# A change to a kernel

A Trainium2 kernel in raw Bass. Each change is traced through the code before it is run; then its result is given, and at the end why.

## The inputs

From the reference program:

~~~python
D_MODEL = 1024
BATCH = 1
SEQ = 1024
DEPTH = 2
DEC_BATCH = 8
DEC_SEQ = 1
PAST_LEN = 256
PAGE_SIZE = 128
N_A_LAYERS = DEPTH // 2
N_B_LAYERS = DEPTH - N_A_LAYERS
HG_HEADS = 8
HG_DK = D_MODEL // HG_HEADS
HG_DV = D_MODEL // HG_HEADS
CHUNK = 64
DA_HEADS = 4
DA_HEAD_DIM = D_MODEL // (2 * DA_HEADS)
Q_BLOCK = 128
N_BUCKETS = 32
MAX_DISTANCE = 128
D_FF = ((-(-8 * D_MODEL // 3)) + 255) // 256 * 256
EPS = 1e-6
kernel_name = 'yoco_hgrn2_diffattn_decode_step'
_drawn_inputs = setup_inputs
def setup_inputs(seed: int = 0) -> dict:
    key = jax.random.key(seed)
    ks = jax.random.split(key, 26)
    n_pages = PAST_LEN // PAGE_SIZE
    n_used = DEC_BATCH * n_pages
    n_pool = n_used + max(1, n_used // 4)
    f32 = jnp.float32
    def nrm(k, shape, scale):
        return jax.random.normal(k, shape, f32) * scale
    def gain(k, shape):
        return 1.0 + 0.02 * jax.random.normal(k, shape, f32)
    kv_shape = (n_pool, PAGE_SIZE, DA_HEADS, 2 * DA_HEAD_DIM)
    page_table = jax.random.permutation(ks[5], n_pool)[:n_used].reshape(DEC_BATCH, n_pages).astype(jnp.int32)
    return {
        'x_prompt': nrm(ks[0], (BATCH, SEQ, D_MODEL), 1.0),
        'x_sample': nrm(ks[1], (DEC_BATCH, DEC_SEQ, D_MODEL), 1.0),
        'cache_k': nrm(ks[2], kv_shape, 1.0),
        'cache_v': nrm(ks[3], kv_shape, 1.0),
        'state_hgrn': nrm(ks[4], (N_A_LAYERS, DEC_BATCH, HG_HEADS, HG_DK, HG_DV), 0.3),
        'page_table': page_table,
        'w_in_a': nrm(ks[6], (N_A_LAYERS, D_MODEL, 4 * D_MODEL), D_MODEL ** -0.5),
        'lower_bound': nrm(ks[7], (N_A_LAYERS + 1, D_MODEL), 0.1),
        'gnorm_a': gain(ks[8], (N_A_LAYERS, D_MODEL)),
        'w_out_a': nrm(ks[9], (N_A_LAYERS, D_MODEL, D_MODEL), D_MODEL ** -0.5),
        'w_q_b': nrm(ks[10], (N_B_LAYERS, D_MODEL, D_MODEL), D_MODEL ** -0.5),
        'lambda_q1': nrm(ks[11], (N_B_LAYERS, DA_HEAD_DIM), 0.1),
        'lambda_k1': nrm(ks[12], (N_B_LAYERS, DA_HEAD_DIM), 0.1),
        'lambda_q2': nrm(ks[13], (N_B_LAYERS, DA_HEAD_DIM), 0.1),
        'lambda_k2': nrm(ks[14], (N_B_LAYERS, DA_HEAD_DIM), 0.1),
        'subln_b': gain(ks[15], (N_B_LAYERS, 2 * DA_HEAD_DIM)),
        'w_out_b': nrm(ks[16], (N_B_LAYERS, D_MODEL, D_MODEL), D_MODEL ** -0.5),
        'kv_norm': gain(ks[17], (D_MODEL,)),
        'w_kv': nrm(ks[18], (D_MODEL, 2 * D_MODEL), D_MODEL ** -0.5),
        'rel_bias': nrm(ks[19], (N_BUCKETS, DA_HEADS), 0.5),
        'norm_mix': gain(ks[20], (DEPTH, D_MODEL)),
        'norm_ffn': gain(ks[21], (DEPTH, D_MODEL)),
        'w_gate_up': nrm(ks[22], (DEPTH, D_MODEL, 2 * D_FF), D_MODEL ** -0.5),
        'w_down': nrm(ks[23], (DEPTH, D_FF, D_MODEL), D_FF ** -0.5),
        'norm_final': gain(ks[24], (D_MODEL,)),
    }
def setup_inputs(seed=0):
    import zlib
    import numpy as np
    out = dict(_drawn_inputs(seed))
    spreads = {}
    factors = {'gnorm_a': 4.17,
     'lambda_q2': 64.0,
     'lambda_k2': 29.721,
     'subln_b': 28.805,
     'kv_norm': 2.875,
     'norm_ffn': 2.76,
     'norm_final': 7.886,
     'lambda_q1': 2.81}
    for name, (base, spread) in spreads.items():
        noise = np.random.default_rng([zlib.crc32(name.encode()), seed]).standard_normal(out[name].shape)
        drawn = base * np.exp(spread * noise) if base else spread * noise
        out[name] = __import__('jax').numpy.asarray(drawn.astype(out[name].dtype))
    for name, factor in factors.items():
        out[name] = (out[name] * factor).astype(out[name].dtype)
    return out
~~~

## The kernel

This version passes the check below. Parts that the changes do not touch are left out, as marked.

~~~python
import math
from contextlib import ExitStack
import numpy as np
import concourse.bass as bass
from concourse import mybir
F32 = mybir.dt.float32
F32R = mybir.dt.float32r
BF16 = mybir.dt.bfloat16
I32 = mybir.dt.int32
ALU = mybir.AluOpType
ACT = mybir.ActivationFunctionType
AX = mybir.AxisListType.X
P = 128
D = 1024
C = D // P
SEQ = 1024
NB = SEQ // P
DEC = 8
T = SEQ + DEC
# ... lines 20 to 25 left out
AH = 4
# ... lines 27 to 30 left out
EPS = 1e-6
# ... lines 32 to 52 left out
def build(nc, i, o):
    ctx = ExitStack()
    with ctx:
        base = (nc.sbuf_base + 63) // 64 * 64
        cursor = [base]
        def at(name, shape, dt, offset):
            return nc.alloc_sbuf_tensor_at(name, shape, dt, offset=offset)
        def place(name, shape, dt=F32):
            size = int(np.prod(shape[1:])) * (2 if dt == BF16 else 4)
            t = at(name, shape, dt, cursor[0])
            cursor[0] += (size + 31) // 32 * 32
            return t
        x_at = cursor[0]
        X = place("resid", [P, C, T])
        xh_at = cursor[0]
# ... lines 68 to 73 left out
        WH = [place(f"w_hi{s}", [P, SLAB], F32R) for s in range(2)]
        WL = [place(f"w_lo{s}", [P, SLAB], F32R) for s in range(2)]
        rs_at = cursor[0]
        RS = place("rstd", [P, T])
        ident = place("ident", [P, P])
        ones = place("ones", [P, P])
        CT = place("vectors", [P, 80])
        lbv = place("lower_bound_cols", [P, C])
        oml = place("one_minus_lb", [P, C])
        tmp8 = place("tmp8", [P, 3 * C])
        lam = place("lam", [P, 8])
        epst = place("eps_col", [P, 1])
# ... lines 86 to 91 stand in the diff
        FS = place("f_s", [P, DEC])
        DL = place("chunk_decay", [P, NB])
        PT = place("page_ids", [1, DEC * NPG], I32)
        arena = (cursor[0] + 63) // 64 * 64
        assert arena + 65536 <= nc.sbuf_usable_end, (arena, nc.sbuf_usable_end)
        PS = ctx.enter_context(nc.psum_tensor("ps", [P, 8, 512], F32))
        x_spill = nc.dram_tensor("x_spill", (P, C * T), F32, kind="Internal").ap()
        o_spill = nc.dram_tensor("o_spill", (P, C * T), F32, kind="Internal").ap()
        dist_rows = nc.dram_tensor("dist_rows", (AH, 384), F32, kind="Internal").ap()
        IO_BEFORE = (NB + 1, NB)
        def sem(name):
            return ctx.enter_context(nc.semaphore(name))
# ... lines 104 to 177 left out
        at_s_full = sem("at_s_full")
        at_av_full = sem("at_av_full")
        at_turned = sem("at_turned")
        at_ot_turned = sem("at_ot_turned")
        rel_in = sem("rel_in")
        rel_ready = sem("rel_ready")
        dist_full = sem("dist_full")
        bias_ready = sem("bias_ready")
        at_logits = sem("at_logits")
        at_a = sem("at_a")
# ... lines 188 to 202 stand in the diff
        d_prod = sem("d_prod")
        d_a = sem("d_a")
        d_diag = sem("d_diag")
        d_o = sem("d_o")
# ... lines 207 to 244 left out
        OPENED = 1
# ... lines 246 to 254 left out
        S_K = S_F0 + 3 * NPAIR
        S_V, S_Q, S_WOB, S_F1 = S_K + 4, S_K + 8, S_K + 12, S_K + 16
# ... lines 257 to 276 left out
        S = [part(f"scores{s}", [P, P]) for s in range(2)]
# ... lines 278 to 293 left out
        KT = part("k_feat", [P, C, SEQ])
        VTOK = part("v_rows", [P, NB, D])
        SF = at("kv_chunk", [P, T], F32, x_at)
        TKS = at("k_rows", [P, NB, P], F32, x_at + T * 4)
        TSS = at("kv_rows_sample", [DEC, P], F32, x_at + T * 4 + 4096)
        QA = at("q_all", [P, C, T], F32, x_at)
# ... lines 300 to 307 stand in the diff
        DR = at("dist_vals", [AH, 384], F32, xh_at + 4352)
        KPG = [[at(f"k_page{s}{g}", [P, D], F32, arena + (2 * s + g) * 4096) for g in range(2)] for s in range(2)]
        VPG = [[at(f"v_page{s}{g}", [P, D], F32, arena + (4 + 2 * s + g) * 4096) for g in range(2)] for s in range(2)]
        KPT = [at(f"k_page_feat{g}", [P, C, P], F32, arena + (8 + g) * 4096) for g in range(2)]
# ... lines 312 to 329 left out
        YT = [at(f"y_rows{s}", [P, D], F32, xh_at + s * 4096) for s in range(2)]
        YS = at("y_rows_sample", [DEC, D], F32, xh_at + 8192)
# ... lines 332 to 337 left out
            return NORMS.index(ph)
        def whole_before(ph):
            return C * len([x for x in SCALINGS[:SCALINGS.index(ph)] if x not in ("woa", "wob")])
        def hi_before(ph):
# ... lines 342 to 347 stand in the diff
            eng.drain().then_inc(phase_done, 1)
            eng.wait_ge(phase_done, phases_through(name))
        @block.sync
        def _(sp):
            def slab(n, parts):
                sp.wait_ge(w_split, n + OPENED)
                for dst, src in parts:
                    sp.dma_start(dst, src).then_inc(w_staged, 16)
# ... lines 356 to 365 stand in the diff
                gu = i["w_gate_up"][l].rearrange("(k p) n -> p k n", p=P)
                dn = i["w_down"][l].rearrange("(j k p) n -> j p k n", k=2, p=P)
                def gate_up(n, c):
                    slab(n, [(st8[:, :, u, :], gu[:, :, bass.ds(c * P + u * DFF, P)]) for u in range(2)])
                def down(n, j):
                    slab(n, [(wd_st[:, u:u + 1, :], dn[bass.ds(j, 1), :, u:u + 1, :].squeeze(0))
                             for u in range(2)])
                gate_up(n0, 0)
                gate_up(n0 + 1, 1)
                with sp.Fori(0, NPAIR - 1) as j:
                    gate_up(j * 3 + n0 + 2, j * 2 + 2)
                    gate_up(j * 3 + n0 + 3, j * 2 + 3)
                    down(j * 3 + n0 + 4, j)
                down(n0 + 3 * NPAIR - 1, NPAIR - 1)
            x_rows = i["x_prompt"].rearrange("a (b p) d -> (a b) p d", p=P)
            for b in range(NB):
                sp.dma_start(xs[:, b, :], x_rows[b]).then_inc(chunk_in[b], 16)
            sp.dma_start(xss[:], i["x_sample"].rearrange("b a d -> (b a) d")).then_inc(xs_in, 16)
            with sp.Fori(0, HEADS) as h:
                for s in range(2):
                    slab(h * 2 + s, [(st8[:, :, u, :], w_in[:, :, bass.ds(h * P + (2 * s + u) * D, P)])
                                     for u in range(2)])
            square(S_WOA, 4, i["w_out_a"][0])
# ... lines 389 to 394 stand in the diff
            def pages(cache, dst, signal, j, s):
                for g in range(NPG):
                    pid = sp.value_load(PT[0:1, bass.ds(j * 4 + 2 * s + g, 1)], min_val=0,
                                        max_val=i["cache_k"].shape[0] - 1)
                    sp.dma_start(dst[s][g][:], cache[bass.ds(pid, 1)].squeeze(0)).then_inc(signal[s], 16)
            sp.wait_ge(pt_in, 16)
# ... lines 401 to 404 left out
            with sp.Fori(1, DEC // 2) as j:
                for s in range(2):
                    sp.wait_ge(pg_turned, j * 4 + (2 * s - 2))
                    pages(kc, KPG, k_page_in, j, s)
            with sp.Fori(1, DEC // 2) as j:
# ... lines 410 to 416 stand in the diff
                sp.wait_ge(io_copied[0], IO_BEFORE[0] + b + 1)
                sp.wait_ge(io_copied[1], IO_BEFORE[1] + b + 1)
                sp.dma_start(y_rows[b], YT[b % 2][:]).then_inc(y_out[b % 2], 16)
            sp.wait_ge(io_copied[0], IO_BEFORE[0] + NB + 1)
            sp.dma_start(o["y_sample"].rearrange("b a d -> (b a) d"), YS[:]).then_inc(y_out[0], 16)
            sp.wait_ge(y_out[0], 16 * (NB // 2 + 1))
            sp.wait_ge(y_out[1], 16 * NB // 2)
        @block.gpsimd
        def _(pool):
# ... lines 426 to 449 left out
            g.memset(stat[:], 0.0).then_inc(consts, 1)
            def split(n, s):
                pool.wait_ge(w_staged, n * 32 + 32)
                pool.wait_ge(w_used, n + 1)
                g.tensor_tensor(WH[s][:], WST[:], ones[:, 0:1].to_broadcast([P, SLAB]), ALU.mult).then_inc(w_hi, 1)
                pool.wait_ge(w_hi, n + 1)
                g.tensor_tensor(WL[s][:], WST[:], WH[s][:], ALU.subtract).then_inc(w_split, 1)
            def hg_gate(h):
                pool.wait_ge(hg_on, h)
                pool.wait_ge(hg_g_ready, h)
                g.tensor_tensor(O[:], O[:], G[:], ALU.mult).then_inc(hg_head_done, 1)
            def hg_head(h, first):
# ... lines 462 to 465 left out
                g.tensor_tensor(Q, RAW[:, 0, :], ones[:, 0:1].to_broadcast([P, T]), ALU.mult).then_inc(hg_q_ready, 1)
# ... lines 467 to 471 left out
                g.tensor_tensor(QE[:], Q[:, 0:SEQ], EB[:], ALU.mult).then_inc(hg_qe_ready, 1)
                pool.wait_ge(hg_nl_exp, h + 1)
                pool.wait_ge(hg_k_ready, h + 1)
                g.tensor_tensor(E[:, NL, :], E[:, NL, :], K[:, 0:SEQ], ALU.mult).then_inc(hg_nl_ready, 1)
                pool.wait_ge(hg_fs_ready, h + 1)
                pool.wait_ge(s0_in, h * 16 + 16)
                g.tensor_tensor(S0[:], S0[:], FS[:].unsqueeze(2).to_broadcast([P, DEC, P]), ALU.mult).then_inc(hg_s0f, 1)
# ... lines 479 to 496 left out
        def _(pe):
# ... lines 498 to 527 left out
            def projection(ph, n0, count):
                base = groups_before(ph)
                with pe.Fori(0, count // 2) as j:
                    pe.wait_ge(w_split, j * 2 + n0 + 1 + OPENED)
                    pe.wait_ge(proj_free, j * 12 + (base + 6))
                    first_slab(ph, n0 % 2, proj_full, j * 12 + base + OPENED)
                    pe.wait_ge(w_split, j * 2 + n0 + 2 + OPENED)
                    for m in range(2):
                        for t in range(NT):
                            pe.wait_ge(proj_free, j * 12 + (base + 6 + 3 * m + t + 1))
                            group((n0 + 1) % 2, m, t, 3 * m + t).then_inc(proj_full, 1)
# ... lines 539 to 608 left out
            pe.matmul(PS[:, 6, 0:2], ones[:], lam[:, 6:8], start=True, stop=True).then_inc(lam_full, 1)
# ... lines 610 to 634 left out
            def hg_turn_k(h, c):
                pe.wait_ge(hg_kt_ready, h * 8 + c + OPENED)
                pe.transpose(PS[:, 5, 0:P], E[:, NL, c * P:(c + 1) * P], ident[:]).then_inc(hg_klt_full, 1)
# ... lines 638 to 705 left out
            def kv(ph, n0):
                base, before = groups_before(ph), 0 if ph == "k" else 3 * C
                with pe.Fori(0, 2) as j:
                    for s in range(2):
                        pe.wait_ge(w_split, j * 2 + n0 + s + 1 + OPENED)
                        for m in range(2):
# ... lines 712 to 715 left out
                            for t in range(NT):
# ... lines 717 to 719 left out
                                group((n0 + s) % 2, m, t, t).then_inc(proj_full, 1)
# ... lines 721 to 724 left out
                            for b in range(NB):
                                last = pe.transpose(PS[:, 3 + b // 4, (b % 4) * P:(b % 4 + 1) * P], SF[:, b * P:(b + 1) * P], ident[:])
                                if b % 4 == 3:
                                    last.then_inc(chunk_turned, 1)
                            pe.transpose(PS[0:DEC, 5, 0:P], SF[:, SEQ:T], ident[:]).then_inc(chunk_turned, 1)
# ... lines 730 to 732 left out
            projection("q", S_Q, 4)
            barrier(pe, "q")
            pe.wait_ge(rel_in, 32)
            pe.wait_ge(rel_ready, 1)
# ... lines 737 to 778 stand in the diff
                    pe.wait_ge(k_page_in[s], j * 32 + 32)
                    for g in range(NPG):
                        pe.wait_ge(pg_copied, j * 4 + 2 * s + g + OPENED)
                        for m in range(C):
                            last = pe.transpose(PS[:, m // 4, (m % 4) * P:(m % 4 + 1) * P],
                                                KPG[s][g][:, m * P:(m + 1) * P], ident[:])
                        last.then_inc(pg_turned, 1)
                        pe.wait_ge(pg_copied, j * 4 + 2 * s + g + 1 + OPENED)
                        for m in range(C):
                            col = g * 64 + (m % 2) * 32 + (m // 2) * 8 + s
                            last = pe.matmul(PS[:, 2, bass.ds(j * 2 + col, 1)], KPT[g][:, m, :],
                                             QA[:, m, bass.ds(j * 2 + (SEQ + s), 1)], start=True, stop=True)
# ... lines 791 to 839 left out
        def _(act):
# ... lines 841 to 847 left out
            for name, r, n in rows:
                src = bass.AP(i[name].tensor, 0, [[P, n], [1, P]])
                act.dma_start(RS[r:r + n, 0:P], src).then_inc(vec_in, 16)
            act.dma_start(PT[:], bass.AP(i["page_table"].tensor, 0, [[DEC * NPG, 1], [1, DEC * NPG]])).then_inc(pt_in, 16)
            act.dma_start(c31[:], bass.AP(i["rel_bias"].tensor, (NBUCKET - 1) * AH, [[0, P], [1, AH]])).then_inc(c31_in, 16)
            for b in range(NB):
                act.wait_ge(io_full[0], b + 1)
                a.copy(X[:, 0:4, b * P:(b + 1) * P], PS[:, 0, :].rearrange("p (c n) -> p c n", c=4)).then_inc(io_copied[0], 1)
            act.wait_ge(io_full[0], NB + 1)
            a.copy(X[:, :, SEQ:T], PS[:, 0, 0:64].rearrange("p (c n) -> p c n", c=C)).then_inc(io_copied[0], 1)
            act.wait_ge(lb_diff, 1)
            a.activation(tmp8[:, 0:8], tmp8[:, 0:8], ACT.Exp)
            a.activation(tmp8[:, 16:24], tmp8[:, 16:24], ACT.Exp).then_inc(lb_exp, 1)
            act.wait_ge(lam_full, 1)
            a.activation(lam[:, 0:2], PS[:, 6, 0:2], ACT.Exp).then_inc(lam_exp, 1)
            barrier(act, "loaded")
            def norm(ph):
# ... lines 865 to 867 left out
                a.activation(rs3, PS[:, 0:NT, 0:TS], ACT.Ln, bias=epst[:], scale=1.0 / D).then_inc(norm_ln, 1)
                act.wait_ge(norm_ln, nth(ph) + 1)
                a.activation(RS[:], RS[:], ACT.Exp, scale=-0.5).then_inc(norm_rs, 1)
            def square_projection(ph):
                with act.Fori(0, C) as m:
                    act.wait_ge(proj_free, m * 3 + (groups_before(ph) + 9))
                    a.activation(SQ[:, bass.ds(m, 1), :], X[:, bass.ds(m, 1), :], ACT.Square).then_inc(norm_sq, 1)
            def square_ffn(ph):
                F = 0 if ph == "f0" else 2 * NPAIR
                with act.Fori(0, C) as m:
                    act.wait_ge(ffn_down_free, m * 3 + (F * 12 + 24 * (NPAIR - 1) + 5))
                    a.activation(XH32[:, bass.ds(m, 1), :], X[:, bass.ds(m, 1), :], ACT.Square).then_inc(norm_sq, 1)
            def split_hi(ph):
                for c in range(C):
                    act.wait_ge(whole_ready, whole_before(ph) + c + 1)
                    a.copy(XH[:, c, :], XL32[:, c, :]).then_inc(hi_ready, 1)
            def copy_projection(ph, count, dst):
                base = groups_before(ph)
                with act.Fori(0, count) as n:
                    for q in range(2 * NT):
                        m, t = q // NT, q % NT
                        act.wait_ge(proj_full, n * 6 + (base + q + 1) + OPENED)
                        a.copy(dst[:, bass.ds(n * 2 + m, 1), tile(t)], PS[:, q:q + 1, 0:TS]).then_inc(proj_free, 1)
            for c in range(C):
                a.activation(XH32[:, c, :], X[:, c, :], ACT.Square).then_inc(norm_sq, 1)
# ... lines 893 to 938 left out
            def hg_head(h, first, more):
# ... lines 940 to 951 left out
                a.activation(K, LN1[:], ACT.Exp, scale=-1.0).then_inc(hg_r_ready, 1)
# ... lines 953 to 957 left out
                a.activation(EB[:], B[:], ACT.Exp).then_inc(hg_eb_ready, 1)
                act.wait_ge(hg_nl_diff, h + 1)
                a.activation(E[:, NL, :], E[:, NL, :], ACT.Exp).then_inc(hg_nl_exp, 1)
                act.wait_ge(hg_logf_ready, h + 1)
                a.activation(FS[:], FS[:], ACT.Exp).then_inc(hg_fs_ready, 1)
                for l in range(NL):
# ... lines 964 to 966 left out
                    a.activation(el[:, :, 0, :], el[:, :, 0, :], ACT.Exp, scale=-1.0).then_inc(hg_eexp, 1)
# ... lines 968 to 979 left out
                a.copy(O[:, SEQ:T], PS[:, 6, 0:DEC]).then_inc(hg_o_copied, 1)
                act.wait_ge(hg_s1_ready, h * 8 + 8)
                act.dma_start(state_out[bass.ds(h, 1)].squeeze(0), S0[:]).then_inc(s1_out, 16)
                for c in range(NB):
# ... lines 984 to 988 left out
                    a.copy(O[:, c * P:(c + 1) * P], PS[:, 6, 0:P]).then_inc(hg_o_copied, 1)
# ... lines 990 to 994 left out
                act.dma_start(o["new_state_prompt"][0, 0][bass.ds(h, 1)].squeeze(0), ST[:]).then_inc(hg_state_out, 16)
                act.wait_ge(hg_o_copied, h * 9 + 9 + OPENED)
                a.activation(RS[:], O[:], ACT.Square).then_inc(hg_osq, 1)
# ... lines 998 to 1015 left out
            for c in range(C):
                act.wait_ge(chunk_in[c], 32)
                a.copy(XH[:, c, :], XL32[:, c, :]).then_inc(hi_ready, 1)
# ... lines 1019 to 1022 left out
            def ffn(ph):
                F = 0 if ph == "f0" else 2 * NPAIR
                def chunk(c, par, k, used):
# ... lines 1026 to 1030 left out
                    for t in range(NT):
                        act.wait_ge(ffn_prod, c * 3 + (F * 3 + t + 1))
                        a.copy(HH[par][:, k, tile(t)], HF[:, tile(t)]).then_inc(ffn_hh, 1)
# ... lines 1034 to 1046 left out
            def kv(ph, out_p, out_s):
# ... lines 1048 to 1050 left out
                with act.Fori(0, C) as m:
                    act.wait_ge(chunk_turned, m * 3 + done * 3 * C + OPENED)
                    act.wait_ge(chunk_kept, m + done * C + OPENED)
                    for t in range(NT):
                        act.wait_ge(proj_full, m * 3 + (base + t + 1) + OPENED)
                        a.copy(SF[:, tile(t)], PS[:, t, 0:TS]).then_inc(proj_free, 1)
                    act.wait_ge(proj_free, m * 3 + (base + 9))
                    if ph == "k":
                        a.copy(KT[:, bass.ds(m, 1), :], SF[:, 0:SEQ].unsqueeze(1))
                        a.copy(KS[:, bass.ds(m, 1), :], SF[:, SEQ:T].unsqueeze(1)).then_inc(chunk_kept, 1)
                    else:
                        a.copy(VSF[:, bass.ds(m, 1), :], SF[:, SEQ:T].unsqueeze(1)).then_inc(chunk_kept, 1)
                    act.wait_ge(rows_ready, m * 3 + (done * 3 * C + 3) + OPENED)
                    src = TKS[:] if ph == "k" else VTOK[:, :, bass.ds(m * P, P)]
                    act.dma_start(rows_p[:, :, bass.ds(m * P, P)], src).then_inc(rows_out, 16)
                    act.dma_start(rows_s[:, bass.ds(m * P, P)], TSS[:]).then_inc(rows_out, 16)
# ... lines 1067 to 1072 left out
            copy_projection("q", 4, QA)
            barrier(act, "q")
            act.dma_start(OH[:], i["distance_onehots"]).then_inc(rel_in, 16)
            act.dma_start(RBX[0:NBUCKET, :], i["rel_bias"]).then_inc(rel_in, 16)
            act.wait_ge(dist_ready, 1)
            act.dma_start(dist_rows, DR[:]).then_inc(bias_dma, 16)
# ... lines 1079 to 1126 stand in the diff
            with act.Fori(0, DEC) as b:
                for g in range(NPG):
                    act.wait_ge(pg_turned, b * 2 + g + 1)
                    act.wait_ge(pg_scored, b * 2 + OPENED)
                    for u in range(2):
                        last = a.copy(KPT[g][:, 4 * u:4 * u + 4, :], PS[:, u, :].rearrange("p (m n) -> p m n", m=4))
                    last.then_inc(pg_copied, 1)
            act.wait_ge(pg_scored, DEC * NPG + OPENED)
            a.copy(STS[:], PS[:, 2, 0:P].rearrange("p (g n) -> p g n", g=NPG)).then_inc(d_sts, 1)
            act.wait_ge(d_bias_full, 1)
            a.copy(DB[:], PS[0:64, 4, 0:PAST + 1]).then_inc(d_bias, 1)
            act.wait_ge(d_max, 1)
            a.activation(DLG[:], DLG[:], ACT.Exp, bias=DST[:, 0:1], accum_out=DST[:, 1:2]).then_inc(d_exp, 1)
            act.wait_ge(d_a_full, 1)
            a.copy(DAT[:], PS[:, 5, 0:P].rearrange("p (g n) -> p g n", g=NPG))
            a.copy(DAN[:], PS[:, 6, 0:64]).then_inc(d_at, 1)
            act.wait_ge(d_o, 1)
            a.activation(DSQ[:], DO[:], ACT.Square).then_inc(d_sq, 1)
            act.wait_ge(d_ss_full, 1)
            a.copy(DSQ[:].rearrange("p c b -> p (c b)"), PS[:, 3, 0:64]).then_inc(d_ss, 1)
            act.wait_ge(d_ss_sum, 1)
            a.activation(DRS[:], DRS[:], ACT.Ln, bias=epst[:], scale=1.0 / 256).then_inc(d_ln, 1)
            act.wait_ge(d_ln, 1)
            a.activation(DRS[:], DRS[:], ACT.Exp, scale=-0.5).then_inc(d_rstd, 1)
            barrier(act, "dattn")
            act.dma_start(X[:].rearrange("p c t -> p (c t)"), x_spill).then_inc(x_back, 16)
            for c in range(C):
                a.copy(XH[:, c, :], XL32[:, c, :]).then_inc(hi_ready, 1)
# ... lines 1155 to 1162 left out
            for b in range(NB):
# ... lines 1164 to 1166 left out
                a.copy(YT[b % 2][:, 0:512], PS[:, 4 + b % 2, :]).then_inc(io_copied[0], 1)
            act.wait_ge(ys_full, 1)
            a.copy(YS[:], PS[0:DEC, 0:2, :].rearrange("p u n -> p (u n)")).then_inc(io_copied[0], 1)
        @block.vector
        def _(dve):
# ... lines 1172 to 1183 left out
            v.tensor_tensor(lam[:, 7:8], CT[:, 76:77], CT[:, 77:78], ALU.mult).then_inc(lam_prod, 1)
# ... lines 1185 to 1200 left out
            def sum_chunk(ph, squares, c):
                dve.wait_ge(norm_sq, c + (nth(ph) * C + 1))
                dve.wait_ge(norm_acc, c + (nth(ph) * (C - 1) - 1))
                v.tensor_tensor(squares[:, 0:1, :], squares[:, 0:1, :], squares[:, bass.ds(c, 1), :] , ALU.add).then_inc(norm_acc, 1)
            def scale_split(ph, gain, split=True):
# ... lines 1206 to 1208 left out
                for c in range(C):
                    v.scalar_tensor_tensor(out=XL32[:, c, :], in0=X[:, c, :], scalar=vec(gain)[:, c:c + 1], in1=RS[:],
                                           op0=ALU.mult, op1=ALU.mult).then_inc(whole_ready, 1)
# ... lines 1212 to 1218 left out
            def residual_projection(ph, norm_ph):
                base = groups_before(ph)
                def add_chunk(n, m):
                    for t in range(NT):
                        q = NT * m + t
                        dve.wait_ge(proj_full, n * 6 + (base + q + 1) + OPENED)
                        v.tensor_tensor(X[:, bass.ds(n * 2 + m, 1), tile(t)], X[:, bass.ds(n * 2 + m, 1), tile(t)],
                                        PS[:, q:q + 1, 0:TS], ALU.add).then_inc(proj_free, 1)
# ... lines 1227 to 1237 left out
            def hg_norm(h):
                dve.wait_ge(hg_ors, h)
                v.scalar_tensor_tensor(out=O[:], in0=O[:], scalar=vec(G_GN)[:, bass.ds(h - 1, 1)], in1=RS[:],
                                       op0=ALU.mult, op1=ALU.mult).then_inc(hg_on, 1)
            def hg_mask(h, c):
                dve.wait_ge(hg_p_full, h * 8 + c + 1)
                dve.wait_ge(hg_s_ready, h * 8 + c + OPENED)
                v.tensor_tensor(M[:].rearrange("p l n -> p (l n)"), PS[:, 3:5, :].rearrange("p u n -> p (u n)"),
                                mask[:].rearrange("p l n -> p (l n)"), ALU.mult).then_inc(hg_masked, 1)
            def hg_sum(h, c):
                dve.wait_ge(hg_masked, h * 8 + c + 1 + OPENED)
                dve.wait_ge(hg_o_full, h * 9 + (c if c > 1 else 0) + OPENED)
                v.tensor_reduce(S[c % 2][:], M[:].rearrange("p l n -> p n l"), AX, ALU.add).then_inc(hg_s_ready, 1)
# ... lines 1251 to 1260 left out
            def hg_sample(h, b):
                dve.wait_ge(hg_vb_full, h + 1)
                dve.wait_ge(hg_s0f, h + 1)
                v.scalar_tensor_tensor(out=S0[:, b, :], in0=PS[:, 3 + b // 4, (b % 4) * P:(b % 4 + 1) * P],
                                       scalar=K[:, SEQ + b:SEQ + b + 1], in1=S0[:, b, :], op0=ALU.mult,
                                       op1=ALU.add).then_inc(hg_s1_ready, 1)
# ... lines 1267 to 1269 left out
            def hg_head(h, first, more):
                dve.wait_ge(hg_vb_full, h)
                dve.wait_ge(hg_free, h * 12 + 15)
                v.tensor_copy(VS[:], RAW[:, 2, SEQ:T]).then_inc(hg_vs_ready, 1)
                dve.wait_ge(hg_lns_ready, h + 1)
                v.tensor_tensor(LG[:], LN2[:, 0:SEQ], LN1[:, 0:SEQ], ALU.subtract)
                v.tensor_tensor(FS[:], LN2[:, SEQ:T], LN1[:, SEQ:T], ALU.subtract).then_inc(hg_logf_ready, 1)
                dve.wait_ge(hg_logf_ready, h + 1)
                dve.wait_ge(hg_nl_diff, h)
                for c in range(NB):
                    cs = slice(c * P, (c + 1) * P)
                    v.tensor_tensor_scan(B[:, cs], ones[:], LG[:, cs], 0.0, ALU.mult, ALU.add).then_inc(hg_b_ready, 1)
                dve.wait_ge(hg_b_ready, h * 8 + 8)
                for l, bs in enumerate(LEVELS):
                    if l == 5:
                        dve.wait_ge(hg_r_ready, h + 1)
                        v.scalar_tensor_tensor(out=K, in0=RAW[:, 1, :], scalar=oml[:, bass.ds(h, 1)], in1=K,
                                               op0=ALU.mult, op1=ALU.mult).then_inc(hg_k_ready, 1)
# ... lines 1288 to 1297 left out
                for l, bs in enumerate(LEVELS):
# ... lines 1299 to 1304 left out
                    v.tensor_tensor(el, el, kq, ALU.mult).then_inc(hg_e_ready, 1)
# ... lines 1306 to 1333 left out
            def ffn(ph):
                F = 0 if ph == "f0" else 2 * NPAIR
                def chunk(c, par, k, used):
                    for t in range(NT):
# ... lines 1338 to 1340 left out
                        v.tensor_tensor(HF[:, tile(t)], SIL[:, tile(t)], PS[:, 3 + t, 0:TS], ALU.mult).then_inc(ffn_prod, 1)
# ... lines 1342 to 1346 left out
                def add_pair(p, norm_ph=None):
                    dve.wait_ge(ffn_down_free, p * 24 + (F * 12 + 2))
                    for m in range(C):
                        for t in range(NT):
                            q = 3 * m + t
                            dve.wait_ge(ffn_down_full, p * 24 + (F * 12 + q + 1) + OPENED)
                            v.tensor_tensor(X[:, m, tile(t)], X[:, m, tile(t)], PS[:, 6 + q % 2, 0:TS],
                                            ALU.add).then_inc(ffn_down_free, 1)
# ... lines 1355 to 1386 left out
            dve.wait_ge(dist_full, 1)
            v.tensor_copy(DR[:], PS[0:AH, 0, 0:384]).then_inc(dist_ready, 1)
            dve.wait_ge(bias_dma, 32)
            v.tensor_copy(BT[:], HK[:, :, ::-1]).then_inc(bias_ready, 1)
# ... lines 1391 to 1401 stand in the diff
                    last = v.scalar_tensor_tensor(out=PB[n % 2][:, c, near:width], in0=both[:, c, near:width], scalar=SCALE,
                                                  in1=BT[:, bass.ds(h, 1), 256 - (width - near):256].squeeze(1),
# ... lines 1404 to 1428 stand in the diff
            for c in range(2):
                last = v.tensor_tensor(DPR[:].rearrange("p (c h b) -> p c h b", c=2, h=AH)[:, c],
                                       rows(QA[:, :, SEQ:T], c), rows(KS[:], c), ALU.mult)
            last.then_inc(d_prod, 1)
# ... lines 1433 to 1435 left out
            for c in range(2):
                last = v.tensor_copy(DRX[:, c], DRB[:].unsqueeze(2).to_broadcast([NBUCKET + 1, AH, DEC]))
            last.then_inc(d_rel, 1)
            step(v.tensor_copy(DST[32:64, 3:4], lam[32:64, 3:4]))
# ... lines 1440 to 1443 left out
            v.tensor_reduce(DST[:, 0:1], DLG[:], AX, ALU.max, negate=True).then_inc(d_max, 1)
            dve.wait_ge(d_exp, 1)
            step(v.reciprocal(DST[:, 2:3], DST[:, 1:2]))
            v.tensor_scalar(DLG[:], DLG[:], DST[:, 2:3], DST[:, 3:4], ALU.mult, ALU.mult).then_inc(d_weights, 1)
            dve.wait_ge(d_weights, 1)
            v.tensor_scalar(DDG[:], ident[0:64, 0:64], DLG[:, PAST:PAST + 1], None, ALU.mult).then_inc(d_diag, 1)
            dve.wait_ge(d_at, 1)
            v.tensor_tensor(DAS[:], DAT[:, :, 0:32], DAT[:, :, 32:64], ALU.add)
            v.tensor_tensor(DANS[:], DAN[:, 0:32], DAN[:, 32:64], ALU.add).then_inc(d_a, 1)
# ... lines 1453 to 1458 left out
            v.tensor_tensor(DO[:].rearrange("p c b -> p (c b)"), DT1[:].rearrange("p c b -> p (c b)"), PS[:, 7, 0:64],
                            ALU.add).then_inc(d_o, 1)
            dve.wait_ge(d_ss, 1)
            v.tensor_tensor(DRS[:], rows(DSQ[:], 0), rows(DSQ[:], 1), ALU.add).then_inc(d_ss_sum, 1)
# ... lines 1463 to 1503 left out
~~~

## The check

Each version is built for the chip and then run in the instruction-level simulator with its race detector on. The run must end, and the outputs must be finite and agree with the reference within bounds. A version can fail by a data race, a semaphore race, a deadlock, NaN or inf, wrong values, a read of memory that it has not written, or a refusal by the build. The simulator fills memory that was never written with NaN and refuses most reads of bytes that still belong to an earlier tile. The race detector takes semaphore waits and drains, with what follows from them, as order. Queue order serves between TensorE's matmuls and transposes, except in the row-tile case below; on another engine it does not order a compute instruction's write after an earlier compute instruction's read, whatever the distance. It also counts as data races, when nothing orders them, two engines on one PSUM bank and 32-partition quadrant, reads included; two matmuls from different row tiles of one tiling mode into one bank and quadrant; and two Pool instructions in which different Q7 cores both read or both write the same 16 partitions, the cores being counted from each operand's start partition. A wait on an engine's compute instruction covers its earlier compute instructions. Most reads of SBUF or PSUM bytes last written under another tensor's name are refused, padding included.

## Change 1, to the kernel above

~~~diff
--- before.py
+++ after.py
@@ -86,6 +86,9 @@
         lnt = place("ln_table", [P, 1])
         c31 = place("far_bias", [P, AH])
         stat = place("stats", [P, 2, 8])
+        s0e = place("eps_s0_squared", [P, AH, NB])
+        ms = place("mean_square", [P, NB])
+        rfac = place("row_factor", [P, NB])
         KS = place("k_sample", [P, C, DEC])
         VSF = place("v_sample", [P, C, DEC])
         VS = place("v_s", [P, DEC])
@@ -188,15 +191,17 @@
         at_at = sem("at_at")
         at_ot = sem("at_ot")
         at_o = sem("at_o")
-        at_qh = sem("at_qh")
+        at_qb = sem("at_qb")
         c31_in = sem("c31_in")
         dist_ready = sem("dist_ready")
         bias_dma = sem("bias_dma")
         at_max = sem("at_max")
         at_exp = sem("at_exp")
         at_recip = sem("at_recip")
-        at_p0 = sem("at_p0")
-        at_rms = sem("at_rms")
+        at_ms = sem("at_ms")
+        at_var = sem("at_var")
+        at_ln = sem("at_ln")
+        at_scaled = sem("at_scaled")
         at_rstd = sem("at_rstd")
         at_f1 = sem("at_f1")
         d_bias = sem("d_bias")
@@ -300,8 +305,10 @@
         PB = [at(f"probs{s}", [P, 2, SEQ], F32, xh_at + s * 8192) for s in range(2)]
         BT = at("near_bias", [P, AH, 256], F32, xh_at + 16384)
         AT = at("a_tok", [P, NB, P], F32, xh_at + 20480)
-        QH = at("q_head", [P, 2, SEQ], F32, xh_at + 24576)
-        OT = at("o_tok", [P, 2, 256], F32, rs_at)
+        QB = [at(f"q_block{s}", [P, 2, P], F32, xh_at + 24576 + s * 1024) for s in range(2)]
+        OT = ([at(f"o_tok{n}", [P, 256], F32, xh_at + 26624 + n * 1024) for n in range(6)]
+              + [at(f"o_tok{n}", [P, 256], F32, rs_at + (n - 6) * 1024) for n in (6, 7)])
+        OSQ = at("o_square", [P, 256], F32, rs_at + 2048)
         HK = at("hankel", [P, AH, 256], F32, xh_at + 8192)
         OH = at("onehots", [NBUCKET + 1, 384 + PAST + 1], F32, xh_at)
         RBX = at("rel_rows", [NBUCKET + 1, AH], F32, xh_at + 4096)
@@ -342,6 +349,9 @@
             return C * SCALINGS.index(ph)
         def groups_before(ph):
             return 2 * C * NT // 2 * PROJECTIONS.index(ph)
+        AT_LATE = [(), (0, 1)] + [(n,) for n in range(2, NB)]
+        def at_item(h, n, ahead):
+            return h + (n + ahead) // NB, (n + ahead) % NB
         def phases_through(name):
             return 3 * (PHASES.index(name) + 1)
         def barrier(eng, name):
@@ -356,10 +366,10 @@
             st8 = WST[:].rearrange("p (k m n) -> p k m n", k=C, m=2)
             w_in = i["w_in_a"][0].rearrange("(k p) n -> p k n", p=P)
             wd_st = WST[:].rearrange("p (k n) -> p k n", k=2)
-            def square(n0, count, wmat):
+            def square(n0, count, wmat, start=0):
                 src = wmat.rearrange("(k p) n -> p k n", p=P)
                 st = WST[:].rearrange("p (k n) -> p k n", k=C)
-                with sp.Fori(0, count) as j:
+                with sp.Fori(start, count) as j:
                     slab(j + n0, [(st[:, 4 * u:4 * u + 4, :], src[:, 4 * u:4 * u + 4, bass.ds(j * 256, 256)])
                                   for u in range(2)])
             def ffn(n0, l):
@@ -389,6 +399,7 @@
             ffn(S_F0, 0)
             square(S_K, 8, i["w_kv"])
             square(S_Q, 4, i["w_q_b"][0])
+            square(S_WOB, 1, i["w_out_b"][0])
             sp.wait_ge(phase_done, phases_through("attn"))
             kc = i["cache_k"].rearrange("n t h d -> n t (h d)")
             vc = i["cache_v"].rearrange("n t h d -> n t (h d)")
@@ -410,7 +421,7 @@
                 for s in range(2):
                     sp.wait_ge(pv_full, j * 2 + (s - 1))
                     pages(vc, VPG, v_page_in, j, s)
-            square(S_WOB, 4, i["w_out_b"][0])
+            square(S_WOB, 4, i["w_out_b"][0], start=1)
             ffn(S_F1, 1)
             y_rows = o["y_prompt"].rearrange("a (b p) d -> (a b) p d", p=P)
             for b in range(NB):
@@ -737,42 +748,52 @@
             pe.matmul(PS[0:AH, 0, 0:384], RBX[:], OH[:, 0:384], start=True, stop=True).then_inc(dist_full, 1)
             pe.wait_ge(bias_ready, 1)
             def at_scores(h, n):
+                pe.wait_ge(at_qb, h * 8 + n + 1)
                 pe.wait_ge(at_logits, h * 8 + n + OPENED)
                 width = (n + 1) * P
                 for c in range(2):
                     for k0 in range(0, width, 512):
                         k1 = min(width, k0 + 512)
-                        last = pe.matmul(PS[:, 2 * c + k0 // 512, 0:k1 - k0], QH[:, c, n * P:(n + 1) * P],
+                        last = pe.matmul(PS[:, 2 * c + k0 // 512, 0:k1 - k0], QB[n % 2][:, c, :],
                                          KT[:, bass.ds(h * 2 + c, 1), k0:k1].squeeze(1), start=True, stop=True)
                 last.then_inc(at_s_full, 1)
-            def at_values(h, n):
+            def at_turn_weights(h, n):
                 pe.wait_ge(at_a, h * 8 + n + 1)
                 pe.wait_ge(at_at, h * 8 + n + OPENED)
                 for j in range(n + 1):
                     last = pe.transpose(PS[:, 4 + j // 4, (j % 4) * P:(j % 4 + 1) * P], PB[n % 2][:, 0, j * P:(j + 1) * P], ident[:])
                 last.then_inc(at_turned, 1)
+            def at_values(h, n):
                 pe.wait_ge(at_at, h * 8 + n + 1 + OPENED)
                 pe.wait_ge(at_ot, h * 8 + n + OPENED)
                 for j in range(n + 1):
                     last = pe.matmul(PS[:, 6, 0:256], AT[:, j, :], VTOK[:, j, bass.ds(h * 256, 256)],
                                      start=(j == 0), stop=(j == n))
                 last.then_inc(at_av_full, 1)
-            def at_turn(h, n):
-                pe.wait_ge(at_ot, h * 8 + n + 1 + OPENED)
+            def at_turn_rows(h, n):
+                pe.wait_ge(at_scaled, h * 8 + n + 1)
                 pe.wait_ge(at_o, h * 8 + n + OPENED)
                 for c in range(2):
-                    last = pe.transpose(PS[:, 7, c * P:(c + 1) * P], OT[:, n % 2, c * P:(c + 1) * P], ident[:])
+                    last = pe.transpose(PS[:, 7, c * P:(c + 1) * P], OT[n][:, c * P:(c + 1) * P], ident[:])
                 last.then_inc(at_ot_turned, 1)
-            with pe.Fori(0, AH) as h:
-                pe.wait_ge(at_qh, h + 1)
-                at_scores(h, 0)
+            def at_head(h, first, last):
                 for n in range(NB):
-                    if n + 1 < NB:
-                        at_scores(h, n + 1)
-                    at_values(h, n)
-                    if n:
-                        at_turn(h, n - 1)
-                at_turn(h, NB - 1)
+                    if not (last and n == NB - 1):
+                        at_scores(*at_item(h, n, 1))
+                    if not (first and n == 0):
+                        at_values(*at_item(h, n, -1))
+                    at_turn_weights(h, n)
+                    if not first:
+                        for m in AT_LATE[n]:
+                            at_turn_rows(h - 1, m)
+            at_scores(0, 0)
+            at_head(0, True, False)
+            with pe.Fori(1, AH - 1) as h:
+                at_head(h, False, False)
+            at_head(AH - 1, False, True)
+            at_values(AH - 1, NB - 1)
+            for n in range(NB):
+                at_turn_rows(AH - 1, n)
             barrier(pe, "attn")
             with pe.Fori(0, DEC // 2) as j:
                 for s in range(2):
@@ -1079,48 +1100,63 @@
             act.wait_ge(bias_dma, 16)
             act.dma_start(HK[:], bass.AP(dist_rows.tensor, 0, [[1, P], [384, AH], [1, 256]])).then_inc(bias_dma, 16)
             act.wait_ge(bias_ready, 1)
-            def at_softmax(h, n):
-                width = (n + 1) * P
+            def at_query(h, n):
+                act.wait_ge(at_s_full, h * 8 + n - 1 + OPENED)
+                a.copy(QB[n % 2][:], QA[:, bass.ds(h * 2, 2), n * P:(n + 1) * P]).then_inc(at_qb, 1)
+            def at_exps(h, n):
                 act.wait_ge(at_max, h * 8 + n + 1)
                 for c in range(2):
-                    last = a.activation(PB[n % 2][:, c, 0:width], PB[n % 2][:, c, 0:width], ACT.Exp,
+                    last = a.activation(PB[n % 2][:, c, 0:(n + 1) * P], PB[n % 2][:, c, 0:(n + 1) * P], ACT.Exp,
                                         bias=stat[:, n % 2, c:c + 1], accum_out=stat[:, n % 2, 2 + c:3 + c])
                 last.then_inc(at_exp, 1)
-                act.wait_ge(at_recip, h * 8 + n + 1)
-                a.activation(PB[n % 2][:, 0, 0:width], PB[n % 2][:, 0, 0:width], ACT.Copy,
-                             scale=stat[:, n % 2, 4:5]).then_inc(at_p0, 1)
-            def at_values(h, n):
+            def at_copy_weights(h, n):
                 act.wait_ge(at_turned, h * 8 + n + 1 + OPENED)
                 act.wait_ge(at_av_full, h * 8 + n + OPENED)
                 for u in range(n // 4 + 1):
                     k = min(4, n + 1 - 4 * u)
                     last = a.copy(AT[:, 4 * u:4 * u + k, :], PS[:, 4 + u, 0:k * P].rearrange("p (b n) -> p b n", b=k))
                 last.then_inc(at_at, 1)
-                act.wait_ge(at_av_full, h * 8 + n + 1 + OPENED)
-                act.wait_ge(at_ot, h * 8 + n + OPENED)
-                st = stat[:, n % 2, 6:7]
-                a.activation(RS[:, 512:768], PS[:, 6, 0:256], ACT.Square, accum_out=st).then_inc(at_rms, 1)
-                act.wait_ge(at_rms, (h * 8 + n) * 2 + 1)
-                a.activation(st, st, ACT.Ln, bias=epst[:], scale=1.0 / 256).then_inc(at_rms, 1)
-                act.wait_ge(at_rms, (h * 8 + n) * 2 + 2)
-                a.activation(st, st, ACT.Exp, scale=-0.5).then_inc(at_rstd, 1)
+            def at_square(h, n):
+                act.wait_ge(at_ot, h * 8 + n + 1 + OPENED)
+                act.wait_ge(at_var, h)
+                a.activation(OSQ[:], OT[n][:], ACT.Square, scale=1.0 / 16,
+                             accum_out=ms[:, n:n + 1]).then_inc(at_ms, 1)
+            def at_factor(h):
+                act.wait_ge(at_var, h)
+                a.activation(rfac[:], rfac[:], ACT.Ln).then_inc(at_ln, 1)
+                act.wait_ge(at_ln, h)
+                a.activation(rfac[:], rfac[:], ACT.Exp, scale=-0.5).then_inc(at_rstd, 1)
             def at_gain(h, n):
                 act.wait_ge(at_ot_turned, h * 8 + n + 1 + OPENED)
                 for c in range(2):
                     last = a.activation(XL32[:, bass.ds(h * 2 + c, 1), n * P:(n + 1) * P],
                                         PS[:, 7, c * P:(c + 1) * P].unsqueeze(1), ACT.Copy, scale=lam[:, 4 + c:5 + c])
                 last.then_inc(at_o, 1)
-            with act.Fori(0, AH) as h:
-                act.wait_ge(at_s_full, h * 8 + OPENED)
-                a.copy(QH[:], QA[:, bass.ds(h * 2, 2), 0:SEQ]).then_inc(at_qh, 1)
-                at_softmax(h, 0)
+            def at_head(h, first, last):
                 for n in range(NB):
-                    if n + 1 < NB:
-                        at_softmax(h, n + 1)
-                    at_values(h, n)
-                    if n:
-                        at_gain(h, n - 1)
-                at_gain(h, NB - 1)
+                    if not first and n == 1:
+                        at_factor(h)
+                    if not (last and n == NB - 1):
+                        at_exps(*at_item(h, n, 1))
+                    if not (last and n >= NB - 2):
+                        at_query(*at_item(h, n, 2))
+                    if not (first and n == 0):
+                        at_square(*at_item(h, n, -1))
+                    at_copy_weights(h, n)
+                    if not first:
+                        for m in AT_LATE[n]:
+                            at_gain(h - 1, m)
+            at_query(0, 0)
+            at_query(0, 1)
+            at_exps(0, 0)
+            at_head(0, True, False)
+            with act.Fori(1, AH - 1) as h:
+                at_head(h, False, False)
+            at_head(AH - 1, False, True)
+            at_square(AH - 1, NB - 1)
+            at_factor(AH)
+            for n in range(NB):
+                at_gain(AH - 1, n)
             barrier(act, "attn")
             act.dma_start(DOH[:], i["distance_onehots"][:, 384:384 + PAST + 1]).then_inc(rel_in, 16)
             act.dma_start(DRB[0:NBUCKET, :], i["rel_bias"]).then_inc(rel_in, 16)
@@ -1391,11 +1427,10 @@
             dve.wait_ge(bias_ready, 1)
             dve.wait_ge(c31_in, 16)
             both = PS[:, 0:4, :].rearrange("p (c b) n -> p c (b n)", c=2)
-            def at_softmax(h, n):
+            def at_logit(h, n):
                 width, near = (n + 1) * P, max(0, (n - 1) * P)
-                st = stat[:, n % 2, :]
                 dve.wait_ge(at_s_full, h * 8 + n + 1 + OPENED)
-                dve.wait_ge(at_turned, h * 8 + max(0, n - 1) + OPENED)
+                dve.wait_ge(at_turned, h * 8 + n - 1 + OPENED)
                 if near:
                     v.tensor_scalar(PB[n % 2][:, :, 0:near], both[:, :, 0:near], SCALE, c31[:, bass.ds(h, 1)], ALU.mult, ALU.add)
                 for c in range(2):
@@ -1404,25 +1439,53 @@
                                                   op0=ALU.mult, op1=ALU.add)
                 last.then_inc(at_logits, 1)
                 dve.wait_ge(at_logits, h * 8 + n + 1 + OPENED)
-                v.tensor_reduce(st[:, 0:2], PB[n % 2][:, :, 0:width], AX, ALU.max, negate=True).then_inc(at_max, 1)
+                v.tensor_reduce(stat[:, n % 2, 0:2], PB[n % 2][:, :, 0:width], AX, ALU.max, negate=True).then_inc(at_max, 1)
+            def at_weights(h, n):
+                st = stat[:, n % 2, :]
                 dve.wait_ge(at_exp, h * 8 + n + 1)
-                v.reciprocal(st[:, 4:6], st[:, 2:4]).then_inc(at_recip, 1)
+                v.reciprocal(st[:, 4:5], st[:, 3:4]).then_inc(at_recip, 1)
+                v.tensor_scalar(s0e[:, bass.ds(h, 1), n:n + 1].squeeze(1), st[:, 2:3], st[:, 2:3], EPS, ALU.mult, ALU.mult)
                 dve.wait_ge(at_recip, h * 8 + n + 1)
-                v.tensor_scalar(st[:, 5:6], st[:, 5:6], lam[:, 3:4], None, ALU.mult).then_inc(at_f1, 1)
+                v.tensor_scalar(st[:, 5:6], st[:, 4:5], st[:, 2:3], lam[:, 3:4], ALU.mult, ALU.mult).then_inc(at_f1, 1)
                 dve.wait_ge(at_f1, h * 8 + n + 1)
-                dve.wait_ge(at_p0, h * 8 + n + 1)
-                v.scalar_tensor_tensor(out=PB[n % 2][:, 0, 0:width], in0=PB[n % 2][:, 1, 0:width], scalar=st[:, 5:6],
-                                       in1=PB[n % 2][:, 0, 0:width], op0=ALU.mult, op1=ALU.add).then_inc(at_a, 1)
-            def at_values(h, n):
-                dve.wait_ge(at_rstd, h * 8 + n + 1)
-                dve.wait_ge(at_ot_turned, h * 8 + max(0, n - 1) + OPENED)
-                v.tensor_scalar(OT[:, n % 2, :], PS[:, 6, 0:256], stat[:, n % 2, 6:7], None, ALU.mult).then_inc(at_ot, 1)
-            with dve.Fori(0, AH) as h:
-                at_softmax(h, 0)
+                v.scalar_tensor_tensor(out=PB[n % 2][:, 0, 0:(n + 1) * P], in0=PB[n % 2][:, 1, 0:(n + 1) * P],
+                                       scalar=st[:, 5:6], in1=PB[n % 2][:, 0, 0:(n + 1) * P], op0=ALU.mult,
+                                       op1=ALU.add).then_inc(at_a, 1)
+            def at_rows(h, n, turned):
+                dve.wait_ge(at_av_full, h * 8 + n + 1 + OPENED)
+                if turned:
+                    dve.wait_ge(at_ot_turned, (h - 1) * 8 + n + 1 + OPENED)
+                v.tensor_copy(OT[n][:], PS[:, 6, 0:256]).then_inc(at_ot, 1)
+            def at_variance(h):
+                dve.wait_ge(at_ms, h * 8)
+                v.tensor_tensor(rfac[:], ms[:], s0e[:, bass.ds(h - 1, 1), :].squeeze(1), ALU.add).then_inc(at_var, 1)
+            def at_scale(h, n):
+                dve.wait_ge(at_rstd, h + 1)
+                v.tensor_scalar(OT[n][:], OT[n][:], rfac[:, n:n + 1], None, ALU.mult).then_inc(at_scaled, 1)
+            def at_head(h, first, last, rows_turned):
                 for n in range(NB):
-                    if n + 1 < NB:
-                        at_softmax(h, n + 1)
-                    at_values(h, n)
+                    if not (last and n == NB - 1):
+                        at_logit(*at_item(h, n, 1))
+                    if not first:
+                        for m in AT_LATE[n]:
+                            at_scale(h - 1, m)
+                    if not (first and n == 0):
+                        at_rows(*at_item(h, n, -1), turned=rows_turned[n > 0])
+                    if not first and n == 0:
+                        at_variance(h)
+                    if not (last and n == NB - 1):
+                        at_weights(*at_item(h, n, 1))
+            at_logit(0, 0)
+            at_weights(0, 0)
+            at_head(0, True, False, (False, False))
+            at_head(1, False, False, (False, True))
+            with dve.Fori(2, AH - 1) as h:
+                at_head(h, False, False, (True, True))
+            at_head(AH - 1, False, True, (True, True))
+            at_rows(AH - 1, NB - 1, turned=True)
+            at_variance(AH)
+            for n in range(NB):
+                at_scale(AH - 1, n)
             barrier(dve, "attn")
             def rows(ap, c):
                 return ap.rearrange("p (h c) b -> p c h b", c=2)[:, c]
~~~

### Trace

1. Hunks in order.
- New tiles `s0e`, `ms`, `rfac`: 128+32+32 bytes.
- Semaphores: `at_qh`, `at_p0`, `at_rms` go; `at_qb`, `at_ms`, `at_var`, `at_ln`, `at_scaled` come.
- `QH` becomes two `QB` blocks; `OT` becomes eight tiles (six over XH, two over RS); `OSQ` is new.
- `AT_LATE` and `at_item` helpers.
- SP: `square` gains `start`; slab `S_WOB` moves ahead of the attn wait.
- PE: scores, weight turns, values and row turns become a pipeline across heads (banks 0-3, 4-5, 6, 7).
- ACT: query copies, exps, weight copies, squares, one Ln/Exp per head, gains.
- DVE: logits, weights scaled by s0, row copies, variance, row scaling.

2. Space. Is there room for 192 more bytes? Taking the left-out lines 68 to 73 as XH, XL and WST: X, XH, XL 3×33024 = 99072; five weight tiles 40960 give 140032; RS 4128 gives 144160; ident and ones give 145184; CT 320, lbv 32, oml 32, tmp8 96, lam 32, epst 32, lnt 32, c31 32, stat 64 give 145856. The new 192 gives 146048; KS and VSF 512, VS, FS, DL 96, PT 64 give 146720, rounded to 146752. Plus 65536 is 212288. The Trainium skill puts usable SBUF at about 208 KiB (212992), so about 700 bytes remain less `nc.sbuf_base`, whose value is not printed. Likely to fit, not proved.

3. Overlaps. AT ends at xh+24576. `QB` covers 24576 to 26624; `o_tok0..5` cover 26624 to 32768, below 33024. In RS, `o_tok6,7` cover 0 to 2048 and `OSQ` 2048 to 3072, below 4128. Every new view is written under its own name before its first read: QB by `a.copy`, OT by `at_rows`, `ms` by `accum_out`. The old users of XH and RS are behind `barrier(..., "q")`.

4. Prefetched slab. `square(S_WOB, 1, ...)` waits `w_split >= S_WOB+1`, the split of the last q slab. Pool's split still waits `w_used`. The later loop starts at j=1, so slab numbers stay consecutive and each keeps two `w_staged` increments. Pool's calling loop and the WST line are left out; nothing printed gates or aliases them differently.

5. Query and scores, with item i = 8h+n and the opened semaphores starting at 1. `at_query` waits `at_s_full >= i`. For i=0 and 1 that is met at once; for i=2 it needs 2, scores(0) finished, the reader of `QB[0]`. For i=17 it needs 17, scores(15) finished. `at_scores` waits `at_qb >= i+1` and `at_logits >= i+1`, so logit(i-1) has drained banks 0-3. Closed by these two counts.

6. PB reuse. `at_logit` waits `at_turned >= i`, turn_weights(i-2) finished. For i=0 this is 0, for i=2 it is 2, for i=8 it is 8. The DVE read of `PB[...,1]` in weights(i-2) precedes its `at_a`, hence that turn. ACT's exps wait `at_max >= i+1`. The removed ACT scaling of P0 leaves no reader behind.

7. Stat columns. Could exps(i) overwrite columns 2 and 3 while weights(i-2) reads them? `at_max` for i comes from a DVE instruction after weights(i-2), which moreover waited `at_f1`, covering the `s0e` operation. Column 4 is read after `at_recip`, column 5 after `at_f1`. Column 0:2 is rewritten after DVE waited `at_exp` for i-2. Both pointer scalars are fp32, and the Trainium skill's Vector page requires the same dtype of two in one instruction.

8. Arithmetic. Weights become e0 + e1·(s0/s1)·lam3, s0 times the old weights. The mean square is then s0² times larger, and `s0e` adds EPS·s0². Square with `scale=1.0/16` summed over 256 columns is the mean. Exp(-0.5·Ln) therefore gives the old normalised row. The sum s0 is at least about 1 because the maximum was subtracted, so Ln gets a positive input.

9. Variance and factor. `at_variance(h)` waits `at_ms >= 8h`; the eighth square of head h-1 runs in ACT's trip n=0 of head h, after exps(h,1). DVE issues logit(h,1) and rows(h-1,7) before the variance, so this is no cycle. Is the DVE write of `rfac` ordered after scale(h-2,7) reading it on the same engine? scale precedes rows(h-1,7) on DVE; `at_ot` from that row goes to ACT's square, then `at_ms` returns to DVE: ordered. `at_square` waits `at_var >= h`, so `ms` of the previous head was read. `at_ln` and `at_rstd` count one per head, h after factor(h), and `at_scale(h-1)` waits h.

10. OSQ writes. Are consecutive ACT squares ordered? copy_weights(i) follows square(i-1); its `at_at` lets values(i) run, then `at_av_full`, rows(i), `at_ot`, square(i). Ordered. The last one takes the same route.

11. OT reuse. rows(h,n) overwrites `OT[n]` of head h-1. It waits `at_ot_turned >= 8(h-1)+n+2`, that row's turn. Head 0 has no predecessor, so `turned=False`; head 1's n=0 trip handles (0,7), also False; its n=1 trip handles (1,0) and waits 2. The loop's h=2 n=0 trip handles (1,7) and waits 9. The tail waits 25, and 1+24 is reached. ACT's earlier square of the row precedes `at_rstd`, hence `at_scaled`, hence the turn.

12. Trip n=1 is the tightest for a deadlock. PE: scores(h,2), values(h,0), turn_weights(h,1), turn_rows 0 and 1. DVE: logit(h,2), scale 0 and 1, then rows(h,0), which waits turn_rows(h-1,0). ACT: factor(h) first, then exps, query, square(h,0), copy_weights(h,1), gains. values(h,0) needs rows(h-1,7), from trip 0; turn_weights(h,1) needs weights(h,1) and copy_weights(h,0), both trip 0. So PE reaches turn_rows 0 without rows(h,0). DVE's rows(h,0) then releases ACT's square and gain(0), which releases turn_rows 1. No cycle. Trip n=2 takes rows(h,1), whose turn is in PE trip 1. In trip 7 PE turns row 7 and rows(h,7) comes in the next head's trip 0.

13. Tail. PE runs values(3,7), then eight row turns; ACT square(3,7), factor(4), gains; DVE rows(3,7), variance(4), eight scales. `at_var` reaches 4, `at_scaled` 32, and turns alternate with gains through `at_o`. `at_item(h,7,1)` reaches head 3 at most inside the loops.

14. PSUM. Bank 6 now has PE and DVE only, ordered by `at_av_full` and `at_ot`. Bank 7 is PE and ACT, by `at_ot_turned` and `at_o`. Banks 4-5 close by `at_turned` and `at_at`. PE's values(i) waits `at_ot >= i+1`, rows(i-1) done.

15. Weighing. No fault follows from the printed lines. The riskiest new access is `at_rows` overwriting an `OT` tile of the previous head, closed by its `at_ot_turned` wait. The tight space sum and the left-out Pool loop are the remaining doubts. The forecast is a pass.

Verdict before the run: it passes the check (chance of passing: 84 in 100).

### Result

The version passed the check.

## Why change 1 passed

A near version failed with a data race:

~~~text
PsumBankConflict: PSUM bank conflict (core 0): Activation READ(ps) and the earlier DVE READ(ps) both use PSUM bank 6, partitions 0-31, and nothing orders them: the earlier instruction is DVE instruction #1092 and engine Activation is only synchronized with DVE instructions through #1091.
Prior Instruction I-12727 : DVE TensorCopy wait:S[at_av_full]>=2 out=[dt.float32@o_tok0_120_set:[[256, 128], [1, 256]]] in=[dt.float32@ps_set+3072:[[4096, 128], [1, 256]]]  update:S[at_ot]++1
[cut]
~~~

From that version to this one:

~~~diff
--- before.py
+++ after.py
@@ -1118,7 +1118,7 @@
                 last.then_inc(at_at, 1)
             def at_square(h, n):
-                act.wait_ge(at_av_full, h * 8 + n + 1 + OPENED)
+                act.wait_ge(at_ot, h * 8 + n + 1 + OPENED)
                 act.wait_ge(at_var, h)
-                a.activation(OSQ[:], PS[:, 6, 0:256], ACT.Square, scale=1.0 / 16,
+                a.activation(OSQ[:], OT[n][:], ACT.Square, scale=1.0 / 16,
                              accum_out=ms[:, n:n + 1]).then_inc(at_ms, 1)
             def at_factor(h):
@@ -1467,4 +1467,7 @@
                     if not (last and n == NB - 1):
                         at_logit(*at_item(h, n, 1))
+                    if not first:
+                        for m in AT_LATE[n]:
+                            at_scale(h - 1, m)
                     if not (first and n == 0):
                         at_rows(*at_item(h, n, -1), turned=rows_turned[n > 0])
@@ -1473,7 +1476,4 @@
                     if not (last and n == NB - 1):
                         at_weights(*at_item(h, n, 1))
-                    if not first:
-                        for m in AT_LATE[n]:
-                            at_scale(h - 1, m)
             at_logit(0, 0)
             at_weights(0, 0)
~~~

The easiest place to break is bank 6. `at_values` leaves its product in `PS[:, 6, 0:256]`, and two engines want it: DVE's `at_rows` copies it out and ACT's `at_square` needs its squares. Here `at_square` waits `act.wait_ge(at_ot, h * 8 + n + 1 + OPENED)` and reads `OT[n][:]`, so ACT does not touch bank 6 in this attention pipeline, and the copy it reads is finished: `at_ot` starts at 1 and `at_rows` adds 1.

The near version waited `at_av_full` in `at_square` and read `PS[:, 6, 0:256]`. That count only says the matmul is done; it releases both readers together. The message names exactly this pair: an Activation read of bank 6 and I-12727, `DVE TensorCopy wait:S[at_av_full]>=2`, writing `o_tok0`, which is `at_rows(0, 0)`. ACT was ordered only through DVE #1091, not #1092.

The rule comes from the message and the Trainium skill's PSUM page alike: two engines on one bank and quadrant must be ordered, reads against reads included.

The other tight place is the reuse of `OT`: in trip n=1 DVE issues `at_scale(h - 1, m)` for rows 0 and 1 before `at_rows` for row 0 of head h, whose `at_ot_turned` wait needs that scaling. In the passing order it is met.

On a chip. No chip run of this version is shown, and a pass in the simulator leaves that open.

The trace in hindsight. The forecast was right. Step 14 decided the case: bank 6 has PE and DVE only, ordered by `at_av_full` and `at_ot`. Steps 11 and 12 add the reuse of `OT` without a cycle: (1,0) waits 2, (1,7) waits 9, (3,7) waits 25, and 1+24 is reached. Step 2 rests on left-out lines 68 to 73 and an unprinted `nc.sbuf_base`; its sum, 212288 bytes against 212992, leaves 704 before that base. Step 4 rests on Pool's left-out calling loop. The pass settles, in the check, both the room and the prefetched `S_WOB` slab.

To carry over. When a change gives a matmul's PSUM result to a second engine, check that the two engines' reads of that bank are ordered with each other, not just each with the matmul; reading the first engine's SBUF copy behind its completion count avoids the conflict.
